# A change to a kernel

A Trainium2 kernel in raw Bass. Each change is traced through the code before it is run; then its result is given, and at the end why.

## The inputs

From the reference program:

~~~python
D_MODEL = 1024
BATCH = 1
SEQ = 512
DEPTH = 2
SB_HEADS = 8
SB_HEAD_DIM = 64
SB_WIDTH = SB_HEADS * SB_HEAD_DIM
DIFF_HEADS = 4
DIFF_QK_DIM = 64
DIFF_V_DIM = 2 * DIFF_QK_DIM
DIFF_QK_WIDTH = DIFF_HEADS * 2 * DIFF_QK_DIM
DIFF_V_WIDTH = DIFF_HEADS * DIFF_V_DIM
ROPE_THETA = 500000.0
ROT_DIM = DIFF_QK_DIM // 4
Q_BLOCK = 128
IN_COLS = 3 * SB_WIDTH + 2 * DIFF_QK_WIDTH + DIFF_V_WIDTH + 2 * D_MODEL
PEER_HEADS = 8
PEER_N_KEYS = 128
PEER_N_EXPERTS = PEER_N_KEYS * PEER_N_KEYS
PEER_TOPK = 16
PEER_QUERY_DIM = 256
PEER_HALF_DIM = PEER_QUERY_DIM // 2
PEER_CHUNK = 128
NORM_EPS = 1e-6
kernel_name = "hybrid_sb_diffattn_peer_adaln"
_drawn_inputs = setup_inputs
def setup_inputs(seed: int = 0) -> dict:
    key = jax.random.key(seed)
    ks = jax.random.split(key, 20)
    f32 = jnp.float32
    D = D_MODEL
    nrm = lambda k, shape, s: jax.random.normal(k, shape, f32) * s
    return {
        "x": nrm(ks[0], (BATCH, SEQ, D), 1.0),
        "c": nrm(ks[1], (BATCH, D), 1.0),
        "norm1_g": 1.0 + nrm(ks[2], (DEPTH, D), 0.02),
        "norm2_g": 1.0 + nrm(ks[3], (DEPTH, D), 0.02),
        "ada_w": nrm(ks[4], (DEPTH, D, 6 * D), 0.5 * D ** -0.5),
        "ada_b": nrm(ks[5], (DEPTH, 6 * D), 0.02),
        "w_in": nrm(ks[6], (DEPTH, D, IN_COLS), D ** -0.5),
        "gate_b": nrm(ks[7], (DEPTH, 2 * D), 0.02),
        "diff_lambda": nrm(ks[8], (DEPTH, 4, DIFF_QK_DIM), 0.1),
        "diff_subln_g": 1.0 + nrm(ks[9], (DEPTH, DIFF_V_DIM), 0.02),
        "w_branch_sb": nrm(ks[10], (DEPTH, SB_WIDTH, D), SB_WIDTH ** -0.5),
        "w_branch_diff": nrm(ks[11], (DEPTH, DIFF_V_WIDTH, D), DIFF_V_WIDTH ** -0.5),
        "w_out": nrm(ks[12], (DEPTH, D, D), D ** -0.5),
        "peer_wq": nrm(ks[13], (DEPTH, D, PEER_HEADS * PEER_QUERY_DIM), D ** -0.5),
        "peer_subkeys": nrm(ks[14], (DEPTH, PEER_HEADS, 2, PEER_N_KEYS, PEER_HALF_DIM), PEER_HALF_DIM ** -0.5),
        "peer_u": nrm(ks[15], (DEPTH, PEER_N_EXPERTS, D), D ** -0.5),
        "peer_v": nrm(ks[16], (DEPTH, PEER_N_EXPERTS, D), 1.0),
        "final_g": 1.0 + nrm(ks[17], (D,), 0.02),
    }
def setup_inputs(seed=0):
    import zlib
    import numpy as np
    out = dict(_drawn_inputs(seed))
    spreads = {}
    factors = {'gate_b': 4.031, 'diff_subln_g': 3.279, 'final_g': 2.872}
    for name, (base, spread) in spreads.items():
        noise = np.random.default_rng([zlib.crc32(name.encode()), seed]).standard_normal(out[name].shape)
        drawn = base * np.exp(spread * noise) if base else spread * noise
        out[name] = __import__('jax').numpy.asarray(drawn.astype(out[name].dtype))
    for name, factor in factors.items():
        out[name] = (out[name] * factor).astype(out[name].dtype)
    return out
~~~

## The kernel

This version passes the check below. Parts that the changes do not touch are left out, as marked.

~~~python
import math
from contextlib import ExitStack
import numpy as np
import concourse.bass as bass
from concourse import mybir
F32 = mybir.dt.float32
U32 = mybir.dt.uint32
ALU = mybir.AluOpType
ACT = mybir.ActivationFunctionType
AX = mybir.AxisListType
P = 128
D = 1024
KD = D // P
SEQ = 512
CH = SEQ // P
DEPTH = 2
HD = 64
TURNS = 4
MT = D // P
N_KEYS = 128
N_EXPERTS = N_KEYS * N_KEYS
HEADS = 8
TOPK = 16
EPS = 1e-6
ROT = 16
ROPE_THETA = 500000.0
SCALE = 1.0 / math.sqrt(HD)
MOD_BLOCKS = 6 * D // 512
FIRST_BLOCKS = 4
TURN_BLOCKS = MOD_BLOCKS // TURNS
GATE1, SHIFT2, GAIN2, GATE2, SHIFT1, GAIN1 = range(6)
RING = 8
GCH = 2
UNITS = HEADS * GCH
ROWS = 2 * TOPK
DT0 = GCH * P
ND = CH - GCH
NT = ND * P
TILES = N_KEYS
HALF = TILES // 2
STREAM = 4
STREAMED = 2 * TILES
BATCH = 8
P_ACT = 6
NB = NT // BATCH
BLOCKS = 4
G_START = 302
LOWEST = -3.0e38
LAM_INIT = [0.8 - 0.6 * math.exp(-0.3 * i) for i in range(DEPTH)]
IDENT, NEG_UPPER, NEG_ONES, STRICT, NEG_MASK, ROPE_PERM = range(6)
N_CONST = 6
Y_BANK = [6, 0, 6, 0]
OUT_BANK = [0, 2, 4, 0]
TR_BANK = [0, 2, 4, 2]
A_WQKV = 0
A_SOFT = 6144
A_W = 7168
A_QKV = 8192
A_L = 12288
A_P = 16384
A_WT = 18432
A_YN = 19456
A_ROPE = 19712
A_YSB = 20736
A_YD = 22784
A_MERGED = 24832
A_SIG = 28928
A_WOUT = 8192
A_MW = 0
A_ADAW = 24832
A_ACC = 28928
A_BIAS = 30464
A_RING = 0
A_QW = 20736
A_QST = 23040
A_OUT_TMP = 24064
A_ACT = 8192
A_SC0 = 24576
A_STREAM = 24832
A_H2 = 28928
A_Q1 = 30976
A_ONEHOT = 32512
A_TOPK = 33024
A_ADAW2 = 32256
ARENA = 34304
def build(nc, io, out):
    with ExitStack() as ctx:
        def sb(name, shape, dt=F32):
            return ctx.enter_context(nc.sbuf_tensor(name, shape, dt))
        def sem(name):
            return ctx.enter_context(nc.semaphore(name))
        ps = ctx.enter_context(nc.psum_tensor("ps", [P, 8, 512], F32))
        x = sb("x_res", [P, CH, D])
        hT = sb("hT", [P, KD, SEQ])
        mod = sb("mod", [P, 6, D])
        g_row = sb("g_row", [P, D])
        h_row = sb("h_row", [P, D])
        const = sb("const", [P, N_CONST, P])
        ones = sb("ones", [P, P])
        cos_t = sb("cos_t", [P, SEQ])
        sin_t = sb("sin_t", [P, SEQ])
        c_raw = sb("c_raw", [P, KD])
        c_sig = sb("c_sig", [P, KD])
        c_act = sb("c_act", [P, KD])
# ... lines 105 to 123 left out
        def part(at, *dims):
            n = int(np.prod(dims))
            v = arena[:, at:at + n]
            if len(dims) == 2:
                v = v.rearrange("p (a b) -> p a b", a=dims[0])
            if len(dims) == 3:
                v = v.rearrange("p (a b c) -> p a b c", a=dims[0], b=dims[1])
            return v
# ... lines 132 to 139 left out
        L = part(A_L, 2, CH, SEQ)
# ... lines 141 to 143 left out
        rope_tmp = part(A_ROPE, 2, SEQ)
# ... lines 145 to 159 left out
        act_t = part(A_ACT, HALF, NT)
        stream = part(A_STREAM, STREAM, D)
        u_turned = mod[:, SHIFT1:GAIN1 + 1, :]
        sc0 = part(A_SC0, 2, N_KEYS)
        h2 = part(A_H2, CH, D)
        p1 = mod[:, SHIFT1:GAIN1 + 1, :]
        q1 = part(A_Q1, 2, BATCH * HALF)
        onehot = part(A_ONEHOT, 2 * TOPK, TOPK)
        gsc = x[:, :, :].rearrange("p c d -> p (c d)").rearrange("p (a b c d) -> p a b c d", a=GCH, b=HEADS, c=2)
        dsc = mod[:, GAIN2, :].rearrange("p (a b c d) -> p a b c d", a=2, b=ND, c=2)
        peer_sum = mod[:, 0:GCH, :]
        pre = g_row[:, 0:ND * 3 * P].rearrange("p (a b c) -> p a b c", a=ND, b=3)
        pqgT = h_row[:, 0:3 * NT].rearrange("p (a b) -> p a b", a=3)
        at = [A_TOPK]
        def small(*dims):
            v = part(at[0], *dims)
            at[0] += int(np.prod(dims))
            assert at[0] <= ARENA
            return v
# ... lines 179 to 202 left out
        iota = sb("iota", [P, P])
        expert0 = sb("expert0", [P, DEPTH])
        x_dram = nc.dram_tensor("x_scratch", (P, CH, D), F32, kind="Internal").ap()
        mod_dram = nc.dram_tensor("mod_scratch", (P, 2, D), F32, kind="Internal").ap()
        S = {n: sem(n) for n in (
            "c_in const_in x_in c_sig_done c_act_done zeros_done layer_done small_in lam_summed lam_exped g_in "
            "norm_gain bias_in mod_mm mod_evac acc_done sq_done sq2_done norm_h tr_done hT_ev "
            "q_ev k_ev v_ev dqraw_ev dkraw_ev dv_mm dv_ev rope_mm dq_ready dk_ready "
            "z_done  ln_done L_done b_done w_exp w_masked pv_done ysb_ev "
            "s_done max_done p_exp dw_done wt_done wt_ev y_done y_sq yn_done yt_done yd_ev "
            "sig_done merged_done wout_in wo_done x_upd "
            "query0_done qst0_ev sc0_done sc0_ev query_done qst_ev sc_done sc_ev topk_done gate_exp dots_done gelu_done "
            "row_used st_used ut_done ut_ev a_used a_ev iota_mm iota_ev td_done exp_t_done pre_done pt_done pq_ev p_done q_done g_done gm_done "
            "x_out x_back out_sq out_ready out_done "
            "parked_act parked_dve parked_pool parked_pe parked_sp").split()}
        ada_in = [sem(f"ada_in{i}") for i in range(3)]
# ... lines 219 to 221 left out
        m_mm = [sem(f"m_mm{i}") for i in range(2)]
        q_in = [sem(f"q_in{i}") for i in range(2)]
        row_in = [sem(f"row_in{i}") for i in range(RING)]
        st_in = [sem(f"st_in{i}") for i in range(STREAM)]
        def C(n):
            return const[:, n, :]
        def qcols(kb):
            return SEQ - P * kb
        block = ctx.enter_context(nc.Block())
        @block.sync
        def _(sp):
            def park():
                sp.sem_inc(S["parked_sp"], 1)
            sp.dma_start(c_raw[:, :], io["c"]).then_inc(S["c_in"], 16)
            def load_constants():
                sp.dma_start(const[:, :, :], io["const"]).then_inc(S["const_in"], 16)
                sp.dma_start(cos_t[:, :], io["cos"]).then_inc(S["const_in"], 16)
                sp.dma_start(sin_t[:, :], io["sin"]).then_inc(S["const_in"], 16)
                sp.dma_start(iota16[:, :], io["iota16"].partition_broadcast(P)).then_inc(S["const_in"], 16)
                sp.dma_start(x[:, :, :], io["x"].rearrange("(c p) d -> p c d", p=P)).then_inc(S["x_in"], 16)
            def load_half(half, slot):
                sp.dma_start(ada_w[slot], io["ada_w"][bass.ds(half, 1)]
                             .rearrange("a p k n -> p (a k) n")).then_inc(ada_in[slot], 16)
# ... lines 245 to 258 left out
            with sp.Fori(0, DEPTH) as l:
# ... lines 260 to 319 left out
                def load_u(tile, slot):
                    sp.dma_start(stream[:, slot, :], io["u"][bass.ds(tile * P, P), :]).then_inc(st_in[slot], 16)
                def load_v(tile, slot):
                    sp.dma_start(stream[:, slot, :], io["v"][bass.ds(tile * P, P), :]).then_inc(st_in[slot], 16)
                def first_u(half):
                    for s in range(STREAM):
                        sp.wait_ge(S["st_used"], TILES * l + HALF * half + s + 1)
                        park()
                        load_u(l * TILES + HALF * half + s, s)
                def more_u(tile0, n):
                    with sp.Fori(0, n // STREAM) as r:
                        for s in range(STREAM):
                            tile = l * TILES + tile0 + STREAM * r + s
                            sp.wait_ge(S["ut_done"], 2 * TILES * l + 2 * (tile0 - STREAM + 1 + s) + 2 * STREAM * r)
                            park()
                            load_u(tile, s)
                def all_v(half):
                    for s in range(STREAM):
                        sp.wait_ge(S["ut_done"], 2 * TILES * l + 2 * (HALF * half + HALF - STREAM + s + 1))
                        park()
                        load_v(l * TILES + HALF * half + s, s)
                    with sp.Fori(1, HALF // STREAM) as r:
                        for s in range(STREAM):
                            tile = l * TILES + HALF * half + STREAM * r + s
                            sp.wait_ge(S["st_used"], tile + 1)
                            park()
                            load_v(tile, s)
# ... lines 347 to 362 left out
                first_u(1)
                more_u(HALF + STREAM, HALF - STREAM)
                all_v(1)
                sp.wait_ge(S["gm_done"], 2 * NB * l + 2 * NB + 2)
                park()
                sp.dma_start(mod[:, SHIFT1:GAIN1 + 1, :], mod_dram[:, :, :]).then_inc(S["x_back"], 16)
                sp.wait_ge(S["topk_done"], UNITS * l + UNITS)
                park()
                sp.dma_start(x[:, :, :], x_dram[:, :, :]).then_inc(S["x_back"], 16)
            sp.wait_ge(S["layer_done"], DEPTH + 1)
            park()
# ... lines 374 to 379 left out
        def _(pe):
            def park():
                pe.sem_inc(S["parked_pe"], 1)
# ... lines 383 to 389 left out
            pe.sem_inc(S["st_used"], STREAM)
            pe.sem_inc(S["a_used"], 2)
            def mod_block(n, slot):
                pe.wait_ge(S["acc_done"], 2 * n + 2)
                pe.wait_ge(S["mod_evac"], n)
                pe.matmul(ps[:, 6, :], ones[:, :], mod_acc[:, slot, :], start=True, stop=True).then_inc(S["mod_mm"], 1)
# ... lines 396 to 447 left out
            def turn_u(l, half, tile):
                n = TILES * l + HALF * half + tile
                slot = tile % STREAM
                pe.wait_ge(st_in[slot], 1024 * l + 512 * half + 16 * (tile // STREAM) + 16)
                for h in range(2):
                    pe.wait_ge(S["ut_ev"], 2 * n + h + 1)
                    for k in range(4):
                        kk = 4 * h + k
                        last = pe.transpose(ps[:, 4 + h, k * P:(k + 1) * P], stream[:, slot, kk * P:(kk + 1) * P], C(IDENT))
                    last.then_inc(S["ut_done"], 1)
            def act_tile(l, half, tile):
                n = TILES * l + HALF * half + tile
                if tile % 2 == 0:
                    pe.wait_ge(S["a_ev"], HALF * l + HALF // 2 * half + tile // 2 + 1)
                pe.wait_ge(S["ut_ev"], 2 * n + 4)
                for k in range(KD):
                    last = pe.matmul(ps[:, 6 + tile // 2 % 2, tile % 2 * NT:(tile % 2 + 1) * NT],
                                     u_turned[:, tile % 2, k * P:(k + 1) * P], hT[:, k, DT0:SEQ],
                                     start=(k == 0), stop=(k == KD - 1))
                last.then_inc(S["a_used"], 1)
            def act_tiles(l, half, first, end):
                for tile in range(first, end):
                    if tile + 1 < HALF:
                        turn_u(l, half, tile + 1)
                    act_tile(l, half, tile)
            def turn_picks(l):
                pe.wait_ge(S["a_ev"], HALF * l + HALF // 2 + 2)
                pe.wait_ge(S["pre_done"], l + 1)
                for c in range(ND):
                    for m in range(3):
                        last = pe.transpose(ps[:, 6 + c, m * P:(m + 1) * P], pre[:, c, m, :], C(IDENT))
                    last.then_inc(S["pt_done"], 1)
            def gate_maps(l, half):
                with pe.Fori(0, NB // 2) as g:
                    for s in range(2):
                        b = 2 * NB * l + NB * half + 2 * g + s
                        pe.wait_ge(S["p_done"], b + 1)
                        pe.wait_ge(S["q_done"], b + 1)
                        pe.wait_ge(S["gm_done"], b + 1)
                        for t in range(BATCH):
                            last = pe.matmul(ps[:, 6 + s, t * HALF:(t + 1) * HALF], p1[:, s, t * P:(t + 1) * P],
                                             q1[:, s, t * HALF:(t + 1) * HALF], start=True, stop=True)
                        last.then_inc(S["g_done"], 1)
            def value_tiles(l, half):
                pe.wait_ge(S["gm_done"], 2 * NB * l + NB * half + NB + 2)
                for e in range(HALF):
                    slot = e % STREAM
                    pe.wait_ge(st_in[slot], 1024 * l + 512 * half + 16 * (e // STREAM) + 272)
                    for c in range(ND):
                        for n in range(2):
                            last = pe.matmul(ps[:, 2 * c + n, :], act_t[:, e, c * P:(c + 1) * P],
                                             stream[:, slot, n * 512:(n + 1) * 512],
                                             start=(half == 0 and e == 0), stop=(half == 1 and e == HALF - 1))
                    last.then_inc(S["st_used"], 1)
# ... lines 502 to 507 left out
            def key_products(i, ks):
                for k in ks:
                    last = pe.matmul(ps[:, 1, :], w_qkv[:, 1, k, :], hT[:, k, :], start=(k == 0), stop=(k == KD - 1))
                return last
# ... lines 512 to 642 left out
            with pe.Fori(0, DEPTH) as l:
# ... lines 644 to 690 left out
                        act_tiles(l, 0, 8 * hd, 8 * hd + 8)
                act_tiles(l, 0, 8 * (HEADS - 2), HALF)
                turn_picks(l)
                gate_maps(l, 0)
                value_tiles(l, 0)
                turn_u(l, 1, 0)
                act_tiles(l, 1, 0, HALF)
                gate_maps(l, 1)
                value_tiles(l, 1)
        @block.scalar
        def _(act):
            def park():
                act.sem_inc(S["parked_act"], 1)
# ... lines 704 to 713 left out
            act.sem_inc(S["a_ev"], 2)
            act.sem_inc(S["ut_ev"], 2)
# ... lines 716 to 722 left out
            def square_sum(ch):
                act.activation(h_row[:, :], x[:, ch, :], ACT.Square, accum_out=ss[:, ch:ch + 1])
                act.drain()
# ... lines 726 to 770 left out
            def act_evac(l, half, pair):
                act.wait_ge(S["a_used"], TILES * l + HALF * half + 2 * pair + 4)
                act.activation(act_t[:, 2 * pair:2 * pair + 2, :].rearrange("p a n -> p (a n)"), ps[:, 6 + pair % 2, :],
                               ACT.Gelu).then_inc(S["a_ev"], 1)
            def gates(l, j):
                act.wait_ge(S["topk_done"], UNITS * l + j + 1)
                act.activation(gexp[:, j % 2, :], best[:, j % 2, :], ACT.Exp, bias=nbest[:, j % 2:j % 2 + 1],
                               accum_out=gsum[:, j % 2:j % 2 + 1]).then_inc(S["gate_exp"], 1)
            def gates_t(l, i):
                act.wait_ge(S["td_done"], HEADS * ND * l + 4 * i + 4)
                act.activation(gexp_t, less_t[:, i % 2, :, :], ACT.Exp).then_inc(S["exp_t_done"], 1)
            def gelu_dots(l, j):
                act.wait_ge(S["dots_done"], UNITS * l + j + 1)
                act.activation(gel[:, j % 2, :], dots[:, j % 2, :], ACT.Gelu).then_inc(S["gelu_done"], 1)
            def picks_out(l):
                for c in range(ND):
                    act.wait_ge(S["pt_done"], ND * l + c + 1)
                    act.copy(pqgT[:, :, c * P:(c + 1) * P],
                             ps[:, 6 + c, 0:3 * P].rearrange("p (a n) -> p a n", a=3)).then_inc(S["pq_ev"], 1)
                act.drain()
            def p_batch(l, half, b):
                s = b % 2
                act.wait_ge(S["g_done"], 2 * NB * l + NB * half + b + G_START - 1)
                park()
                for t in range(P_ACT):
                    n = BATCH * b + t
                    act.activation(p1[:, s, t * P:(t + 1) * P], iota[:, :], ACT.Abs, bias=pqgT[:, 1, n:n + 1], scale=-1.0)
                act.drain()
                act.activation(p1[:, s, 0:P_ACT * P], p1[:, s, 0:P_ACT * P], ACT.Relu, bias=1.0,
                               scale=-1.0).then_inc(S["p_done"], 1)
            def unit_gates(l, j):
                gates(l, j)
                gelu_dots(l, j)
            def u_out(l, half, tile):
                n = TILES * l + HALF * half + tile
                act.wait_ge(S["a_used"], n + 1)
                park()
                for h in range(2):
                    act.wait_ge(S["ut_done"], 2 * n + h + 1)
                    act.copy(u_turned[:, tile % 2, h * 512:(h + 1) * 512], ps[:, 4 + h, :]).then_inc(S["ut_ev"], 1)
            def act_tile(l, half, tile):
                if tile + 1 < HALF:
                    u_out(l, half, tile + 1)
                if tile % 2 == 1:
                    act_evac(l, half, tile // 2)
            def channel_mix(l):
                for hd in range(HEADS):
                    stage_query(l, hd, 0)
                    stage_query(l, hd, 1)
                    stage_scores(l, hd)
                    if hd == 0:
                        u_out(l, 0, 0)
                    if hd % 2 == 0 and hd > 0:
                        gates_t(l, hd // 2 - 1)
                    if hd % 2 == 1:
                        unit_gates(l, hd // 2)
                    if hd < HEADS - 2:
                        for tile in range(8 * hd, 8 * hd + 8):
                            act_tile(l, 0, tile)
                for tile in range(8 * (HEADS - 2), HALF):
                    if tile == HALF - 4:
                        gates_t(l, BLOCKS - 1)
                    act_tile(l, 0, tile)
                picks_out(l)
                for b in range(NB):
                    p_batch(l, 0, b)
                for j in range(4, 7):
                    unit_gates(l, j)
                u_out(l, 1, 0)
                for tile in range(HALF):
                    if tile % 13 == 12 or tile == 2:
                        unit_gates(l, 7 + (tile + 1) // 13)
                    act_tile(l, 1, tile)
                for b in range(NB):
                    p_batch(l, 1, b)
                    if b == 2:
                        unit_gates(l, 12)
                for j in range(13, UNITS):
                    unit_gates(l, j)
            def mix(i, t):
# ... lines 851 to 946 left out
        def _(pool):
            def park():
                pool.sem_inc(S["parked_pool"], 1)
            with pool.Fori(0, DEPTH) as l:
                with pool.Fori(0, TURNS) as t:
                    i = l * TURNS + t
                    for u in range(2 * CH):
                        pool.wait_ge(S["w_exp"], 8 * i + u + 1)
                        park()
                        pool.affine_select(out=w_att[:, u % 2, 0:P], in_=w_att[:, u % 2, 0:P], compare_op=ALU.is_gt,
                                           fill=0.0, base=0, pattern=[[1, P]], channel_multiplier=-1
                                           ).then_inc(S["w_masked"], 1)
                def block(n, table, j):
                    for k in range(TOPK):
                        r = TOPK * n + k
                        pool.wait_ge(S["row_used"], UNITS * ROWS * l + r + 1)
                        park()
                        pool.indirect_dma_start(out=ring[:, r % RING, :], out_offset=None, in_=table,
                                                in_offset=bass.IndirectOffsetOnAxis(ap=idx[:, j % 4, k:k + 1], axis=0)
                                                ).then_inc(row_in[r % RING], 16)
                for j in range(UNITS):
                    pool.wait_ge(S["topk_done"], l * UNITS + j + 1)
                    park()
                    block(max(2 * j - 1, 0), io["u"], j)
                    if j > 0:
                        block(2 * j, io["v"], j - 1)
                block(2 * UNITS - 1, io["v"], UNITS - 1)
        @block.vector
        def _(dve):
            def park():
                dve.sem_inc(S["parked_dve"], 1)
# ... lines 978 to 981 left out
                dve.memset(lam_rest[:, i:i + 1], 1.0 - LAM_INIT[i])
                dve.memset(expert0[:, i:i + 1], float(i * N_EXPERTS))
            for name, n in (("layer_done", 1), ("norm_gain", 1), ("dq_ready", 1), ("dk_ready", 1),
                            ("merged_done", 2), ("row_used", RING), ("gm_done", 2), ("g_done", G_START)):
                dve.sem_inc(S[name], n)
            dve.memset(bias_first, 0.0).then_inc(S["zeros_done"], 1)
            dve.wait_ge(S["c_sig_done"], 1)
# ... lines 989 to 1024 left out
            def rope(i, which, raw, dst, bank, done):
                if which:
                    dve.wait_ge(S["dkraw_ev"], i + 1)
                else:
                    dve.wait_ge(S["dqraw_ev"], i + 1)
                dve.tensor_tensor(rope_tmp[:, 0, :], raw, cos_t[:, :], ALU.mult)
                dve.wait_ge(S["rope_mm"], 2 * i + which + 1)
                dve.tensor_tensor(rope_tmp[:, 1, :], ps[:, bank, :], sin_t[:, :], ALU.mult)
                dve.drain()
                dve.tensor_tensor(dst, rope_tmp[:, 0, :], rope_tmp[:, 1, :], ALU.add).then_inc(S[done], 1)
                dve.drain()
            def mix(i, t):
# ... lines 1037 to 1103 left out
            def top_keys(src):
                top8([s_top[:, c, :] for c in range(2)], [i_top[:, c, :] for c in range(2)],
                     [src[:, c, :] for c in range(2)], [sc_work[:, c, :] for c in range(2)])
# ... lines 1107 to 1113 left out
            def split_picks():
                dve.tensor_scalar(pos_hl[:, 0, :], pos[:, :], 4, None, ALU.logical_shift_right)
                dve.tensor_scalar(pos_hl[:, 1, :], pos[:, :], 15, None, ALU.bitwise_and)
                dve.drain()
# ... lines 1118 to 1133 left out
            def topk(l, j):
                par = j % 2
                top_keys(sc0 if j == 0 else gsc[:, par, j // 2, :, :])
                top_sums(best[:, par, :])
                split_picks()
                read_picks(sel_f)
                pick_rows(l, j)
            def topk_dense(l, head, c):
                dve.wait_ge(S["sc_ev"], 2 * (l * HEADS + head) + 4)
                park()
                top_keys(dsc[:, head % 2, c, :, :])
                top_sums(best_t)
                split_picks()
                read_picks(pre[:, c, 0:2, head * TOPK:(head + 1) * TOPK])
                dve.tensor_scalar(less_t[:, head // 2 % 2, 2 * c + head % 2, :], best_t, best_t[:, 0:1], None,
                                  ALU.subtract).then_inc(S["td_done"], 1)
            def gates_dense(l, i):
                dve.wait_ge(S["exp_t_done"], BLOCKS * l + i + 1)
                park()
                dve.tensor_reduce(gsum_t, gexp_t, AX.X, ALU.add)
                dve.drain()
                dve.reciprocal(rsum_t, gsum_t)
                dve.drain()
                return dve.tensor_tensor(pre[:, :, 2, 2 * i * TOPK:2 * (i + 1) * TOPK].rearrange("p c (h k) -> p c h k", h=2),
                                         gexp_t.rearrange("p (c h) k -> p c h k", c=ND),
                                         rsum_t.rearrange("p (c h) -> p c h", c=ND).unsqueeze(3)
                                         .broadcast_to([P, ND, 2, TOPK]), ALU.mult)
# ... lines 1161 to 1167 left out
            def rows(l, first, end):
                for n in range(first, end):
                    block, k = n // TOPK, n % TOPK
                    row = ring[:, n % RING, :]
                    of_u = block == 0 or block % 2 == 1 and block < 2 * UNITS - 1
                    j = (block + 1) // 2 if of_u else min(block // 2 - 1, UNITS - 1) + block // (2 * UNITS - 1)
                    if k == 0 and not of_u:
                        gate_rows(l, j)
                        if j + 2 < UNITS:
                            topk(l, j + 2)
                    dve.wait_ge(row_in[n % RING], 1024 * l + 16 * (n // RING) + 16)
                    if of_u:
                        dve.tensor_tensor_reduce(row, row, h2[:, j % 2, :], 1.0, 0.0, ALU.mult, ALU.add,
                                                 dots[:, j % 2, k:k + 1]).then_inc(S["row_used"], 1)
                        if k == TOPK - 1:
                            dve.drain().then_inc(S["dots_done"], 1)
                    else:
                        total = peer_sum[:, j % 2, :]
                        dve.scalar_tensor_tensor(total, row, coef[:, k:k + 1], total,
                                                 ALU.mult, ALU.add).then_inc(S["row_used"], 1)
                        dve.drain()
            def q_batch(l, half, b):
                s, of = b % 2, slice(BATCH * b, BATCH * (b + 1))
                dve.wait_ge(S["g_done"], 2 * NB * l + NB * half + b + G_START - 1)
                park()
                n = BATCH - P_ACT
                dve.tensor_tensor(p1[:, s, P_ACT * P:BATCH * P].rearrange("p (t i) -> p t i", t=n),
                                  iota[:, :].unsqueeze(1).broadcast_to([P, n, P]),
                                  pqgT[:, 1, BATCH * b + P_ACT:BATCH * (b + 1)].unsqueeze(2).broadcast_to([P, n, P]),
                                  ALU.is_equal)
                q = q1[:, s, :].rearrange("p (t i) -> p t i", t=BATCH)
                dve.tensor_tensor(q, iota[:, half * HALF:(half + 1) * HALF].unsqueeze(1).broadcast_to([P, BATCH, HALF]),
                                  pqgT[:, 0, of].unsqueeze(2).broadcast_to([P, BATCH, HALF]), ALU.is_equal)
                dve.drain()
                dve.tensor_tensor(q, q, pqgT[:, 2, of].unsqueeze(2).broadcast_to([P, BATCH, HALF]),
                                  ALU.mult).then_inc(S["q_done"], 1)
            def gate_batch(l, half, b):
                dve.wait_ge(S["g_done"], 2 * NB * l + NB * half + b + G_START + 1)
                park()
                acts = act_t[:, :, BATCH * b:BATCH * (b + 1)]
                dve.tensor_tensor(acts, acts, ps[:, 6 + b % 2, 0:BATCH * HALF].rearrange("p (t i) -> p i t", t=BATCH),
                                  ALU.mult).then_inc(S["gm_done"], 1)
            def gate_maps(l, half, block):
                for b in range(NB):
                    q_batch(l, half, b)
                    if b >= 1:
                        gate_batch(l, half, b - 1)
                    if b % 2 == 1:
                        n = TOPK * block + b // 2
                        rows(l, n, n + 1)
                gate_batch(l, half, NB - 1)
            def channel_mix(l):
                dve.wait_ge(S["tr_done"], 4 * CH * l + 4 * CH)
                park()
                for hd in range(HEADS):
                    rows(l, 16 * hd, 16 * hd + 8)
                    topk_dense(l, hd, 0)
                    rows(l, 16 * hd + 8, 16 * hd + 16)
                    topk_dense(l, hd, 1)
                    if hd == 0:
                        topk(l, 1)
                    if hd % 2 == 0 and hd > 0:
                        gates_dense(l, hd // 2 - 1)
                gates_dense(l, BLOCKS - 1).then_inc(S["pre_done"], 1)
                dve.wait_ge(S["pq_ev"], ND * l + ND)
                park()
                gate_maps(l, 0, 8)
                rows(l, 16 * 9, 16 * 25)
                dve.wait_ge(S["a_ev"], HALF * l + HALF + 2)
                park()
                gate_maps(l, 1, 25)
                rows(l, 16 * 26, 16 * 32)
            def add_to_x(l):
                dve.wait_ge(S["x_back"], 32 * l + 32)
                park()
                for c in range(GCH):
                    dve.tensor_tensor(peer_sum[:, c, :], peer_sum[:, c, :], mod[:, GATE2, :], ALU.mult)
                dve.wait_ge(S["st_used"], TILES * l + TILES + STREAM)
                park()
                for c in range(ND):
                    dve.tensor_tensor(h2[:, c, :], ps[:, 2 * c:2 * c + 2, :].rearrange("p a n -> p (a n)"),
                                      mod[:, GATE2, :], ALU.mult)
                dve.drain()
                for c in range(GCH):
                    dve.tensor_tensor(x[:, c, :], x[:, c, :], peer_sum[:, c, :], ALU.add)
                for c in range(ND):
                    dve.tensor_tensor(x[:, GCH + c, :], x[:, GCH + c, :], h2[:, c, :], ALU.add)
# ... lines 1255 to 1330 left out
    half = ROT // 2
# ... lines 1332 to 1336 left out
    cos_t, sin_t = np.ones((P, SEQ), np.float32), np.zeros((P, SEQ), np.float32)
# ... lines 1338 to 1341 left out
def lay_out(a):
    L = DEPTH
# ... lines 1344 to 1369 left out
def kernel(**inputs):
# ... lines 1371 to 1375 left out
    arrays, io = {}, {}
    for name, a in laid.items():
        a = np.ascontiguousarray(a)
        arrays[f"in_{name}_dram"] = a
        io[name] = nc.dram_tensor(f"in_{name}_dram", a.shape, mybir.dt.from_np(a.dtype), kind="ExternalInput").ap()
    out = nc.dram_tensor("out_dram", (1, SEQ, D), F32, kind="ExternalOutput").ap()
# ... lines 1382 to 1385 left out
~~~

## The check

Each version is built for the chip and then run in the instruction-level simulator with its race detector on. The run must end, and the outputs must be finite and agree with the reference within bounds. A version can fail by a data race, a semaphore race, a deadlock, NaN or inf, wrong values, a read of memory that it has not written, or a refusal by the build. The simulator fills memory that was never written with NaN and refuses most reads of bytes that still belong to an earlier tile.

## Change 1, to the kernel above

~~~diff
--- before.py
+++ after.py
@@ -45,6 +45,10 @@
 NB = NT // BATCH
 BLOCKS = 4
 G_START = 302
+G_BANK = [6, 4]
+KEPT = 4
+KEEP0 = 16 * 23
+KEEP1 = 16 * 27
 LOWEST = -3.0e38
 LAM_INIT = [0.8 - 0.6 * math.exp(-0.3 * i) for i in range(DEPTH)]
 IDENT, NEG_UPPER, NEG_ONES, STRICT, NEG_MASK, ROPE_PERM = range(6)
@@ -97,8 +101,8 @@
         h_row = sb("h_row", [P, D])
         const = sb("const", [P, N_CONST, P])
         ones = sb("ones", [P, P])
-        cos_t = sb("cos_t", [P, SEQ])
-        sin_t = sb("sin_t", [P, SEQ])
+        cs = sb("cos_sin", [P, 2, SEQ])
+        cos_t, sin_t = cs[:, 0, :], cs[:, 1, :]
         c_raw = sb("c_raw", [P, KD])
         c_sig = sb("c_sig", [P, KD])
         c_act = sb("c_act", [P, KD])
@@ -163,13 +167,14 @@
         sc0 = part(A_SC0, 2, N_KEYS)
         h2 = part(A_H2, CH, D)
         p1 = mod[:, SHIFT1:GAIN1 + 1, :]
-        q1 = part(A_Q1, 2, BATCH * HALF)
+        q1 = [cs[:, :, :].rearrange("p a n -> p (a n)"), part(A_Q1, D)]
+        kept = [hT[:, 2 * s:2 * s + 2, 0:NT] for s in range(KEPT)]
         onehot = part(A_ONEHOT, 2 * TOPK, TOPK)
         gsc = x[:, :, :].rearrange("p c d -> p (c d)").rearrange("p (a b c d) -> p a b c d", a=GCH, b=HEADS, c=2)
         dsc = mod[:, GAIN2, :].rearrange("p (a b c d) -> p a b c d", a=2, b=ND, c=2)
         peer_sum = mod[:, 0:GCH, :]
         pre = g_row[:, 0:ND * 3 * P].rearrange("p (a b c) -> p a b c", a=ND, b=3)
-        pqgT = h_row[:, 0:3 * NT].rearrange("p (a b) -> p a b", a=3)
+        pqgT = h_row[:, :].rearrange("p (a b) -> p a b", a=4)
         at = [A_TOPK]
         def small(*dims):
             v = part(at[0], *dims)
@@ -203,6 +208,7 @@
         iota = sb("iota", [P, P])
         expert0 = sb("expert0", [P, DEPTH])
         x_dram = nc.dram_tensor("x_scratch", (P, CH, D), F32, kind="Internal").ap()
+        gate_dram = nc.dram_tensor("gate_scratch", (P, NB, BATCH * HALF), F32, kind="Internal").ap()
         mod_dram = nc.dram_tensor("mod_scratch", (P, 2, D), F32, kind="Internal").ap()
         S = {n: sem(n) for n in (
             "c_in const_in x_in c_sig_done c_act_done zeros_done layer_done small_in lam_summed lam_exped g_in "
@@ -212,7 +218,7 @@
             "s_done max_done p_exp dw_done wt_done wt_ev y_done y_sq yn_done yt_done yd_ev "
             "sig_done merged_done wout_in wo_done x_upd "
             "query0_done qst0_ev sc0_done sc0_ev query_done qst_ev sc_done sc_ev topk_done gate_exp dots_done gelu_done "
-            "row_used st_used ut_done ut_ev a_used a_ev iota_mm iota_ev td_done exp_t_done pre_done pt_done pq_ev p_done q_done g_done gm_done "
+            "row_used st_used ut_done ut_ev a_used a_ev iota_mm iota_ev td_done exp_t_done pre_done pt_done pq_ev p_done q_done g_done gm_done gs_done kept_used "
             "x_out x_back out_sq out_ready out_done "
             "parked_act parked_dve parked_pool parked_pe parked_sp").split()}
         ada_in = [sem(f"ada_in{i}") for i in range(3)]
@@ -222,6 +228,8 @@
         m_mm = [sem(f"m_mm{i}") for i in range(2)]
         q_in = [sem(f"q_in{i}") for i in range(2)]
         row_in = [sem(f"row_in{i}") for i in range(RING)]
+        kept_out = [sem(f"kept_out{i}") for i in range(KEPT)]
+        kept_in = [sem(f"kept_in{i}") for i in range(KEPT)]
         st_in = [sem(f"st_in{i}") for i in range(STREAM)]
         def C(n):
             return const[:, n, :]
@@ -235,8 +243,8 @@
             sp.dma_start(c_raw[:, :], io["c"]).then_inc(S["c_in"], 16)
             def load_constants():
                 sp.dma_start(const[:, :, :], io["const"]).then_inc(S["const_in"], 16)
-                sp.dma_start(cos_t[:, :], io["cos"]).then_inc(S["const_in"], 16)
-                sp.dma_start(sin_t[:, :], io["sin"]).then_inc(S["const_in"], 16)
+                sp.dma_start(cos_t, io["cos"]).then_inc(S["const_in"], 16)
+                sp.dma_start(sin_t, io["sin"]).then_inc(S["const_in"], 16)
                 sp.dma_start(iota16[:, :], io["iota16"].partition_broadcast(P)).then_inc(S["const_in"], 16)
                 sp.dma_start(x[:, :, :], io["x"].rearrange("(c p) d -> p c d", p=P)).then_inc(S["x_in"], 16)
             def load_half(half, slot):
@@ -338,6 +346,13 @@
                         sp.wait_ge(S["ut_done"], 2 * TILES * l + 2 * (HALF * half + HALF - STREAM + s + 1))
                         park()
                         load_v(l * TILES + HALF * half + s, s)
+                    if half == 0:
+                        with sp.Fori(0, NB // KEPT) as r:
+                            for s in range(KEPT):
+                                sp.wait_ge(S["gs_done"], NB * l + KEPT * r + s + 3)
+                                park()
+                                sp.dma_start(gate_dram[:, bass.ds(KEPT * r + s, 1), :]
+                                             .rearrange("p a (b n) -> p (a b) n", b=2), kept[s]).then_inc(kept_out[s], 16)
                     with sp.Fori(1, HALF // STREAM) as r:
                         for s in range(STREAM):
                             tile = l * TILES + HALF * half + STREAM * r + s
@@ -363,9 +378,11 @@
                 first_u(1)
                 more_u(HALF + STREAM, HALF - STREAM)
                 all_v(1)
-                sp.wait_ge(S["gm_done"], 2 * NB * l + 2 * NB + 2)
+                sp.wait_ge(S["a_used"], TILES * l + TILES + 2)
                 park()
                 sp.dma_start(mod[:, SHIFT1:GAIN1 + 1, :], mod_dram[:, :, :]).then_inc(S["x_back"], 16)
+                sp.dma_start(cos_t, io["cos"]).then_inc(S["x_back"], 16)
+                sp.dma_start(sin_t, io["sin"]).then_inc(S["x_back"], 16)
                 sp.wait_ge(S["topk_done"], UNITS * l + UNITS)
                 park()
                 sp.dma_start(x[:, :, :], x_dram[:, :, :]).then_inc(S["x_back"], 16)
@@ -477,20 +494,25 @@
                     for m in range(3):
                         last = pe.transpose(ps[:, 6 + c, m * P:(m + 1) * P], pre[:, c, m, :], C(IDENT))
                     last.then_inc(S["pt_done"], 1)
-            def gate_maps(l, half):
+            def gate_maps(l):
                 with pe.Fori(0, NB // 2) as g:
                     for s in range(2):
-                        b = 2 * NB * l + NB * half + 2 * g + s
+                        b = NB * l + 2 * g + s
                         pe.wait_ge(S["p_done"], b + 1)
                         pe.wait_ge(S["q_done"], b + 1)
                         pe.wait_ge(S["gm_done"], b + 1)
+                        pe.wait_ge(S["gs_done"], b + 1)
                         for t in range(BATCH):
-                            last = pe.matmul(ps[:, 6 + s, t * HALF:(t + 1) * HALF], p1[:, s, t * P:(t + 1) * P],
-                                             q1[:, s, t * HALF:(t + 1) * HALF], start=True, stop=True)
+                            last = pe.matmul(ps[:, G_BANK[s] + t // 4, t % 4 * P:(t % 4 + 1) * P],
+                                             p1[:, s, t * P:(t + 1) * P], q1[s][:, t * P:(t + 1) * P], start=True, stop=True)
                         last.then_inc(S["g_done"], 1)
             def value_tiles(l, half):
-                pe.wait_ge(S["gm_done"], 2 * NB * l + NB * half + NB + 2)
+                if half == 0:
+                    pe.wait_ge(S["gm_done"], NB * l + NB + 2)
+                    pe.wait_ge(S["gs_done"], NB * l + NB + 2)
                 for e in range(HALF):
+                    if half == 1 and e % (HALF // 2) == 0:
+                        pe.wait_ge(S["kept_used"], 2 * NB * l + NB * (e // (HALF // 2)) + NB + KEPT)
                     slot = e % STREAM
                     pe.wait_ge(st_in[slot], 1024 * l + 512 * half + 16 * (e // STREAM) + 272)
                     for c in range(ND):
@@ -691,11 +713,10 @@
                         act_tiles(l, 0, 8 * hd, 8 * hd + 8)
                 act_tiles(l, 0, 8 * (HEADS - 2), HALF)
                 turn_picks(l)
-                gate_maps(l, 0)
+                gate_maps(l)
                 value_tiles(l, 0)
                 turn_u(l, 1, 0)
                 act_tiles(l, 1, 0, HALF)
-                gate_maps(l, 1)
                 value_tiles(l, 1)
         @block.scalar
         def _(act):
@@ -784,20 +805,34 @@
                 act.activation(gel[:, j % 2, :], dots[:, j % 2, :], ACT.Gelu).then_inc(S["gelu_done"], 1)
             def picks_out(l):
                 for c in range(ND):
+                    of = slice(c * P, (c + 1) * P)
                     act.wait_ge(S["pt_done"], ND * l + c + 1)
-                    act.copy(pqgT[:, :, c * P:(c + 1) * P],
-                             ps[:, 6 + c, 0:3 * P].rearrange("p (a n) -> p a n", a=3)).then_inc(S["pq_ev"], 1)
+                    act.copy(pqgT[:, 0:3, of], ps[:, 6 + c, 0:3 * P].rearrange("p (a n) -> p a n", a=3)).then_inc(S["pq_ev"], 1)
+                    act.mul(pqgT[:, 3, of], ps[:, 6 + c, 2 * P:3 * P], -1.0)
                 act.drain()
-            def p_batch(l, half, b):
+            def p_batch(l, b):
                 s = b % 2
-                act.wait_ge(S["g_done"], 2 * NB * l + NB * half + b + G_START - 1)
+                act.wait_ge(S["g_done"], NB * l + b + G_START - 1)
                 park()
                 for t in range(P_ACT):
                     n = BATCH * b + t
                     act.activation(p1[:, s, t * P:(t + 1) * P], iota[:, :], ACT.Abs, bias=pqgT[:, 1, n:n + 1], scale=-1.0)
                 act.drain()
-                act.activation(p1[:, s, 0:P_ACT * P], p1[:, s, 0:P_ACT * P], ACT.Relu, bias=1.0,
-                               scale=-1.0).then_inc(S["p_done"], 1)
+                for t in range(P_ACT):
+                    n = BATCH * b + t
+                    last = act.activation(p1[:, s, t * P:(t + 1) * P], p1[:, s, t * P:(t + 1) * P], ACT.Relu,
+                                          bias=pqgT[:, 2, n:n + 1], scale=pqgT[:, 3, n:n + 1])
+                last.then_inc(S["p_done"], 1)
+            def keep_batch(l, b):
+                bank, slot = G_BANK[b % 2], b % KEPT
+                act.wait_ge(S["gm_done"], NB * l + b + 3)
+                park()
+                if b >= KEPT:
+                    act.wait_ge(kept_out[slot], 16 * (NB // KEPT) * l + 16 * (b // KEPT))
+                    park()
+                act.copy(kept[slot].rearrange("p a (t i) -> p a t i", t=4),
+                         ps[:, bank:bank + 2, :].rearrange("p a (t i) -> p a t i", t=4)[:, :, :, HALF:2 * HALF]
+                         ).then_inc(S["gs_done"], 1)
             def unit_gates(l, j):
                 gates(l, j)
                 gelu_dots(l, j)
@@ -822,8 +857,8 @@
                         u_out(l, 0, 0)
                     if hd % 2 == 0 and hd > 0:
                         gates_t(l, hd // 2 - 1)
-                    if hd % 2 == 1:
-                        unit_gates(l, hd // 2)
+                    if hd in (1, 2, 4, 5, 7):
+                        unit_gates(l, (1, 2, 4, 5, 7).index(hd))
                     if hd < HEADS - 2:
                         for tile in range(8 * hd, 8 * hd + 8):
                             act_tile(l, 0, tile)
@@ -833,18 +868,19 @@
                     act_tile(l, 0, tile)
                 picks_out(l)
                 for b in range(NB):
-                    p_batch(l, 0, b)
-                for j in range(4, 7):
+                    p_batch(l, b)
+                    if b >= 1:
+                        keep_batch(l, b - 1)
+                    if b == 16:
+                        unit_gates(l, 5)
+                keep_batch(l, NB - 1)
+                for j in range(6, 9):
                     unit_gates(l, j)
                 u_out(l, 1, 0)
                 for tile in range(HALF):
-                    if tile % 13 == 12 or tile == 2:
-                        unit_gates(l, 7 + (tile + 1) // 13)
+                    if tile in (4, 19, 33, 48):
+                        unit_gates(l, 9 + (4, 19, 33, 48).index(tile))
                     act_tile(l, 1, tile)
-                for b in range(NB):
-                    p_batch(l, 1, b)
-                    if b == 2:
-                        unit_gates(l, 12)
                 for j in range(13, UNITS):
                     unit_gates(l, j)
             def mix(i, t):
@@ -956,9 +992,21 @@
                         pool.affine_select(out=w_att[:, u % 2, 0:P], in_=w_att[:, u % 2, 0:P], compare_op=ALU.is_gt,
                                            fill=0.0, base=0, pattern=[[1, P]], channel_multiplier=-1
                                            ).then_inc(S["w_masked"], 1)
+                def read_kept(r, half):
+                    slot = r % KEPT
+                    pool.wait_ge(S["kept_used"], 2 * NB * l + NB * half + r + 1)
+                    park()
+                    if half == 0 and r < KEPT:
+                        pool.wait_ge(kept_out[slot], 16 * (NB // KEPT) * l + 16 * (NB // KEPT))
+                        park()
+                    pool.dma_start(kept[slot], gate_dram[:, r, :].rearrange("p (a n) -> p a n", a=2)).then_inc(kept_in[slot], 16)
                 def block(n, table, j):
                     for k in range(TOPK):
                         r = TOPK * n + k
+                        if r in range(KEEP0, KEEP0 + NB):
+                            read_kept(r - KEEP0, 0)
+                        if r in range(KEEP1, KEEP1 + NB):
+                            read_kept(r - KEEP1, 1)
                         pool.wait_ge(S["row_used"], UNITS * ROWS * l + r + 1)
                         park()
                         pool.indirect_dma_start(out=ring[:, r % RING, :], out_offset=None, in_=table,
@@ -982,7 +1030,7 @@
                 dve.memset(lam_rest[:, i:i + 1], 1.0 - LAM_INIT[i])
                 dve.memset(expert0[:, i:i + 1], float(i * N_EXPERTS))
             for name, n in (("layer_done", 1), ("norm_gain", 1), ("dq_ready", 1), ("dk_ready", 1),
-                            ("merged_done", 2), ("row_used", RING), ("gm_done", 2), ("g_done", G_START)):
+                            ("merged_done", 2), ("row_used", RING), ("gm_done", 2), ("gs_done", 2), ("kept_used", KEPT), ("g_done", G_START)):
                 dve.sem_inc(S[name], n)
             dve.memset(bias_first, 0.0).then_inc(S["zeros_done"], 1)
             dve.wait_ge(S["c_sig_done"], 1)
@@ -1027,9 +1075,9 @@
                     dve.wait_ge(S["dkraw_ev"], i + 1)
                 else:
                     dve.wait_ge(S["dqraw_ev"], i + 1)
-                dve.tensor_tensor(rope_tmp[:, 0, :], raw, cos_t[:, :], ALU.mult)
+                dve.tensor_tensor(rope_tmp[:, 0, :], raw, cos_t, ALU.mult)
                 dve.wait_ge(S["rope_mm"], 2 * i + which + 1)
-                dve.tensor_tensor(rope_tmp[:, 1, :], ps[:, bank, :], sin_t[:, :], ALU.mult)
+                dve.tensor_tensor(rope_tmp[:, 1, :], ps[:, bank, :], sin_t, ALU.mult)
                 dve.drain()
                 dve.tensor_tensor(dst, rope_tmp[:, 0, :], rope_tmp[:, 1, :], ALU.add).then_inc(S[done], 1)
                 dve.drain()
@@ -1186,59 +1234,70 @@
                         dve.scalar_tensor_tensor(total, row, coef[:, k:k + 1], total,
                                                  ALU.mult, ALU.add).then_inc(S["row_used"], 1)
                         dve.drain()
-            def q_batch(l, half, b):
-                s, of = b % 2, slice(BATCH * b, BATCH * (b + 1))
-                dve.wait_ge(S["g_done"], 2 * NB * l + NB * half + b + G_START - 1)
-                park()
-                n = BATCH - P_ACT
-                dve.tensor_tensor(p1[:, s, P_ACT * P:BATCH * P].rearrange("p (t i) -> p t i", t=n),
-                                  iota[:, :].unsqueeze(1).broadcast_to([P, n, P]),
-                                  pqgT[:, 1, BATCH * b + P_ACT:BATCH * (b + 1)].unsqueeze(2).broadcast_to([P, n, P]),
-                                  ALU.is_equal)
-                q = q1[:, s, :].rearrange("p (t i) -> p t i", t=BATCH)
-                dve.tensor_tensor(q, iota[:, half * HALF:(half + 1) * HALF].unsqueeze(1).broadcast_to([P, BATCH, HALF]),
-                                  pqgT[:, 0, of].unsqueeze(2).broadcast_to([P, BATCH, HALF]), ALU.is_equal)
-                dve.drain()
-                dve.tensor_tensor(q, q, pqgT[:, 2, of].unsqueeze(2).broadcast_to([P, BATCH, HALF]),
+            def q_batch(l, b):
+                s, n = b % 2, BATCH - P_ACT
+                of, rest = slice(BATCH * b, BATCH * (b + 1)), slice(BATCH * b + P_ACT, BATCH * (b + 1))
+                dve.wait_ge(S["g_done"], NB * l + b + G_START - 1)
+                park()
+                p = p1[:, s, P_ACT * P:BATCH * P].rearrange("p (t i) -> p t i", t=n)
+                dve.tensor_tensor(p, iota[:, :].unsqueeze(1).broadcast_to([P, n, P]),
+                                  pqgT[:, 1, rest].unsqueeze(2).broadcast_to([P, n, P]), ALU.is_equal)
+                dve.tensor_tensor(q1[s].rearrange("p (t i) -> p t i", t=BATCH),
+                                  iota[:, :].unsqueeze(1).broadcast_to([P, BATCH, P]),
+                                  pqgT[:, 0, of].unsqueeze(2).broadcast_to([P, BATCH, P]), ALU.is_equal)
+                dve.drain()
+                dve.tensor_tensor(p, p, pqgT[:, 2, rest].unsqueeze(2).broadcast_to([P, n, P]),
                                   ALU.mult).then_inc(S["q_done"], 1)
-            def gate_batch(l, half, b):
-                dve.wait_ge(S["g_done"], 2 * NB * l + NB * half + b + G_START + 1)
+            def gate_batch(l, b):
+                bank = G_BANK[b % 2]
+                dve.wait_ge(S["g_done"], NB * l + b + G_START + 1)
                 park()
                 acts = act_t[:, :, BATCH * b:BATCH * (b + 1)]
-                dve.tensor_tensor(acts, acts, ps[:, 6 + b % 2, 0:BATCH * HALF].rearrange("p (t i) -> p i t", t=BATCH),
-                                  ALU.mult).then_inc(S["gm_done"], 1)
-            def gate_maps(l, half, block):
+                gate = ps[:, bank:bank + 2, :].rearrange("p a (t i) -> p (a t) i", t=4)[:, :, 0:HALF]
+                dve.tensor_tensor(acts, acts, gate.rearrange("p t i -> p i t"), ALU.mult).then_inc(S["gm_done"], 1)
+            def gate_maps(l, row0):
                 for b in range(NB):
-                    q_batch(l, half, b)
+                    q_batch(l, b)
                     if b >= 1:
-                        gate_batch(l, half, b - 1)
-                    if b % 2 == 1:
-                        n = TOPK * block + b // 2
-                        rows(l, n, n + 1)
-                gate_batch(l, half, NB - 1)
+                        gate_batch(l, b - 1)
+                    rows(l, row0 + b, row0 + b + 1)
+                gate_batch(l, NB - 1)
+            def kept_batch(l, part, r):
+                slot = r % KEPT
+                dve.wait_ge(kept_in[slot], 32 * (NB // KEPT) * l + 16 * (NB // KEPT) * part + 16 * (r // KEPT) + 16)
+                acts = act_t[:, 32 * part:32 * part + 32, BATCH * r:BATCH * (r + 1)].rearrange("p e (a t) -> p e a t", a=2)
+                gate = kept[slot].rearrange("p a (t i) -> p i a t", t=4)[:, 32 * part:32 * part + 32]
+                dve.tensor_tensor(acts, acts, gate, ALU.mult).then_inc(S["kept_used"], 1)
+            def kept_maps(l, part, row0):
+                dve.wait_ge(S["a_ev"], HALF * l + HALF // 2 + HALF // 4 * (part + 1) + 2)
+                park()
+                for r in range(NB):
+                    kept_batch(l, part, r)
+                    rows(l, row0 + r, row0 + r + 1)
             def channel_mix(l):
                 dve.wait_ge(S["tr_done"], 4 * CH * l + 4 * CH)
                 park()
                 for hd in range(HEADS):
-                    rows(l, 16 * hd, 16 * hd + 8)
+                    rows(l, 20 * hd, 20 * hd + 10)
                     topk_dense(l, hd, 0)
-                    rows(l, 16 * hd + 8, 16 * hd + 16)
-                    topk_dense(l, hd, 1)
                     if hd == 0:
                         topk(l, 1)
+                    rows(l, 20 * hd + 10, 20 * hd + 20)
+                    topk_dense(l, hd, 1)
                     if hd % 2 == 0 and hd > 0:
                         gates_dense(l, hd // 2 - 1)
                 gates_dense(l, BLOCKS - 1).then_inc(S["pre_done"], 1)
+                rows(l, 160, 164)
                 dve.wait_ge(S["pq_ev"], ND * l + ND)
                 park()
-                gate_maps(l, 0, 8)
-                rows(l, 16 * 9, 16 * 25)
-                dve.wait_ge(S["a_ev"], HALF * l + HALF + 2)
-                park()
-                gate_maps(l, 1, 25)
-                rows(l, 16 * 26, 16 * 32)
+                gate_maps(l, 164)
+                rows(l, 196, KEEP0)
+                kept_maps(l, 0, KEEP0)
+                rows(l, KEEP0 + NB, KEEP1)
+                kept_maps(l, 1, KEEP1)
+                rows(l, KEEP1 + NB, UNITS * ROWS)
             def add_to_x(l):
-                dve.wait_ge(S["x_back"], 32 * l + 32)
+                dve.wait_ge(S["x_back"], 64 * l + 64)
                 park()
                 for c in range(GCH):
                     dve.tensor_tensor(peer_sum[:, c, :], peer_sum[:, c, :], mod[:, GATE2, :], ALU.mult)
~~~

### Trace

1. Hunks in order.
- Constants: G_BANK=[6,4], KEPT=4, KEEP0=368, KEEP1=432.
- cos_t and sin_t become halves of one tensor `cs` [P,2,512].
- q1[0] becomes `cs`, q1[1] an arena part. `kept` is four views of hT, columns 0:256. pqgT takes four rows of h_row.
- New DRAM gate_dram and semaphores gs_done, kept_used, kept_out[4], kept_in[4].
- SP: stores kept to gate_dram inside all_v(0); reloads cos and sin on x_back; the mod reload waits on a_used.
- PE: one gate_maps over 128 keys, banks 6-7 and 4-5; new waits in value_tiles.
- ACT: pqgT row 3, the weight inside p_batch, keep_batch, a new unit_gates schedule.
- Pool: read_kept. DVE: initial counts, q_batch, gate_batch, kept_maps, new row ranges, x_back 64 per layer.

2. Space and shapes. `cs` equals the two old tables; hT and h_row do not grow. q1[1] is 30976+1024=32000, under A_ONEHOT=32512. kept[s] is [P,2,256], s=0..3 covering the eight k rows. pqgT is 4x256=1024, all of h_row. Other users of h_row 768:1024 during the picks would be in left-out lines; the printed one, square_sum, is norm scratch.

3. Is the gate product right? q1 one-hots key 0 over 128; p1 one-hots key 1, now times the weight. ACT computes Relu(g - g*|d|): d=0 gives g, d=1 gives exactly 0, larger d clamps to 0, since a softmax weight is positive. The Trainium skill lets ACTIVATE take scale and bias as [128,1] operands. Row 3 (-g) is written by `act.mul`, then `act.drain()`, and only ACT reads it. Each DVE p slice is multiplied after `dve.drain()`, and q_done rides that last op. Matmul t writes bank G_BANK[s]+t//4, columns 128*(t%4): four outputs of 512 bytes per bank, each start=True with no accumulation, so clearing bits over the bank harms nothing.

4. PSUM reuse. NB=32. PE batch b waits gm_done and gs_done >= 32l+b+1, both starting at 2: b=0 needs 1; b=2 needs 3, meaning gate 0 and keep 0 have finished; b=31 needs 32, meaning batch 29. keep_batch waits gm_done >= b+3, so ACT reads a bank pair only after DVE has read it. While ACT reads 6-7, DVE may read 4-5: different banks, which the collision rule allows. First batch over banks 6-7: picks_out read them earlier and p_done follows its drain. Batch 1 over banks 4-5: the u_out copies precede it on ACT. Afterwards, does turn_u(1,0) overwrite bank 4 too early? `pe.wait_ge(S["gs_done"], NB * l + NB + 2)` and the gm twin in value_tiles(0) stand in front.

5. p1 and q1 reuse: g_done starts at 302, and b waits on b+301. b=2 needs 303, so batch 0 is done; layer 1 b=0 needs 333 of 334. The gate wait of b+303 is exactly batch b done. u_out(1,0) overwrites p1[0] only after ut_done from turn_u, issued after the gate matmuls, and matmuls complete in program order.

6. Is hT 0:256 free when ACT writes it? Queries read all of hT, but all heads precede turn_picks on PE, and ACT passes pt_done first. act_tile reads only `hT[:, k, DT0:SEQ]`, 256 upward, disjoint from kept.

7. kept stores. SP waits gs_done >= b+3 for batch b, that is 2+b+1. keep_batch(4) waits kept_out[0] >= 16; batch 31 waits kept_out[3] >= 112; in layer 1 add 128. SP sits in this loop before further v tiles, but those follow value_tiles, which needs the gates anyway. No cycle: ACT waits on the SP store, whose only wait is on an earlier ACT copy.

8. kept loads. The first four reads wait kept_out >= 128l+128, so every store in each slot has landed before Pool reads DRAM or overwrites the slot. Read r waits kept_used >= 64l+32half+r+1, starting at 4: r=4 needs 5, batch 0 used; half 1 r=0 needs 33, 29 batches used, the last on slot 0 being 28. kept_in per layer is 16 loads of 16 = 256; the wait 256l+128part+16(r//4)+16 matches at r=0 (16), r=31 (128), and part 1 r=0 (144). One load per slot is in flight at a time, heeding the DMA page's warning on shared counts.

9. Layout: bank a, t, key i goes to kept a,(t i), then DRAM and back with a=2; DVE reads `p i a t` against tokens (a t). Token 8r+4a+t matches t//4 and t%4. Keys 64..127 match half 1 tiles; 32part selects its 32.

10. Deadlock in row order? Unit j's v block starts at row 32j+32; its dots end at 32j (unit 0 at 16).
- topk(1) now precedes row 16, which Pool needs; topk_dense(0,0) waits the same sc_ev count as (0,1), so no score knowledge is lost.
- Row 32 falls in hd 1 after topk_dense(1,0), so topk(2), head 1, is safe. Rows 64, 96, 128, 160 need heads 1, 2, 2, 3, all passed.
- ACT gives units 0..4 at hd 1,2,4,5,7. Row 64 is DVE hd 3, unit 1 at ACT hd 2 waiting on row 31; row 96 at hd 4 uses unit 2, waiting on row 63; row 128 at hd 6 uses unit 3, waiting on row 95; unit 4 waits on row 127, needed at 160.
- Row 192 is gate batch 28; unit 5 comes at ACT b=16, dots at row 159.

11. Later rows. Unit 9 at tile 4 needs row 287, unit 10 at tile 19 row 319, unit 11 at tile 33 row 351, unit 12 at tile 48 row 383. kept_maps(0) at row 368 needs a_ev through tile 31, and ACT gets there with units up to 10, all fed by rows below 320. Row 383 lies inside kept_maps(0), which is past its a_ev wait. kept_maps(1) at 432 needs tile 63, and unit 12 is already possible. Row ranges 0-160-164-196-368-400-432-464-512 have no gap. Pool reads r before row KEEP0+r, DVE uses it just before that row, and Pool's wait looks four back: no circle.

12. act_t. act_evac of half 1 waits a_used from PE after value_tiles(0). PE reads e<32 after kept_used +32 and e>=32 after +64, beyond the initial 4, while DVE part 1 touches only e>=32.

13. Is cos restored? DVE overwrites `cs` in q_batch; SP reloads after a_used >= 128l+130, all tiles, later on PE than every gate matmul. x_back rises 4x16=64 per layer, and add_to_x waits 64l+64 before the next layer's rope on DVE. The mod reload over u_turned is guarded by the same count. Waits in left-out lines (spill_x, stage_scores, gate_rows) cannot be checked here.

14. Operands: keep_batch and kept_batch use three free dims; DVE takes one PSUM input in gate_batch and none in kept_batch; Pool touches only SBUF and DRAM. Nothing illegal is printed.

15. No fault was found. The riskiest access is the kept reload into hT, closed by `pool.wait_ge(kept_out[slot], ...)` and the kept_used count; next is `cs` as scratch, closed by the x_back wait. The forecast is a pass, with residual doubt on left-out users of h_row.

Verdict before the run: it passes the check (chance of passing: 83 in 100).

### Result

The version passed the check. It also gave the right result on a Trainium2 chip.

## Why change 1 passed

A near version failed with a data race:

~~~text
PsumBankConflict: PSUM bank conflict (core 0): DVE READ(ps) and the earlier Activation READ(ps) both use PSUM bank 6, partitions 0-31, and nothing orders them: the earlier instruction is Activation instruction #576 and engine DVE is only synchronized with Activation instructions through #563.
Prior Instruction I-9455 : ACT TensorCopy out=[dt.float32@hT_set:[[4096, 128], [512, 2], [1, 256]]] in=[dt.float32@ps_set+3136:[[4096, 128], [128, 8], [1, 64]]]  update:S[gs_done]++1
[cut]
~~~

From that version to this one:

~~~diff
--- before.py
+++ after.py
@@ -826,5 +826,5 @@
             def keep_batch(l, b):
                 bank, slot = G_BANK[b % 2], b % KEPT
-                act.wait_ge(S["g_done"], NB * l + b + G_START + 1)
+                act.wait_ge(S["gm_done"], NB * l + b + 3)
                 park()
                 if b >= KEPT:
~~~

The riskiest place is the shared read of one PSUM bank pair. For each batch DVE's `gate_batch` reads keys 0 to 63 and ACT's `keep_batch` reads keys 64 to 127 of the same banks. The columns are disjoint, but the rule is by bank and quadrant: the Trainium skill's PSUM page says two different engines collide there, a ScalarE read beside a VectorE read included.

`act.wait_ge(S["gm_done"], NB * l + b + 3)` keeps them apart. gm_done starts at 2, so in layer 0 batch 0 needs 3, which only batch 0's gate multiply supplies. The reverse order is closed by `pe.wait_ge(S["gs_done"], b + 1)`: PE refills a pair only after ACT's copy, and DVE reads it again only after the new g_done.

The near version waited on `S["g_done"]` at `NB * l + b + G_START + 1`, the count DVE itself waits for, so both engines were released by the same matmul. Its message fits: the ACT copy I-9455 into hT reads at ps+3136, which is 6·512+64, bank 6 from key 64, and bumps gs_done. The DVE reader is not named; it is likely the `gate_batch` of the same batch. The message and the skill page agree. The near version on a chip was not run.

The trace in hindsight. The forecast was right. Step 4 decided it: gm_done at b+3 puts ACT's read after DVE's, and the gs_done wait guards the refill. Step 10 has one false generality, "Unit j's v block starts at row 32j+32": unit 15 goes through `block(2 * UNITS - 1, ...)`, row 16·31 = 496, where the formula gives 512; no conclusion used it. Step 15 ranked the kept reload above the bank read that the near version broke, though step 4 had closed both sides of that read. The pass settles the doubt over left-out users of h_row and the unseen waits of step 13 for this check; the chip run also gave the right result. Steps 2 and 13 rested partly on left-out lines.

To carry over. When a change splits one PSUM result between DVE and ACT, check that the second reader waits on the first reader's semaphore, not on the matmul's; disjoint columns of one bank and quadrant do not separate them.
